# A change to a kernel

A Trainium2 kernel in raw Bass. Each change is traced through the code before it is run; then its result is given, and at the end why.

## The inputs

From the reference program:

~~~python
D_MODEL = 1024
BATCH = 1
SEQ = 256
DEPTH = 1
DEC_BATCH = 8
DEC_SEQ = 16
PAST_LEN = 128
CHUNK = 64
D_MIX = D_MODEL
D_RET = D_MIX // 2
D_CONV = D_MIX - D_RET
N_RET_HEADS = 4
HEAD_DIM = D_RET // N_RET_HEADS
CONV_W = 3
N_EXPERTS = 32
TOP_K = 4
D_FF = D_MODEL
SWIGLU_LIMIT = 7.0
SWIGLU_ALPHA = 1.702
ROPE_BASE = 10000.0
LN_EPS = 1e-5
GN_EPS = 1e-5
MOE_BLOCK = 128
DEEPNORM_ALPHA = (2.0 * DEPTH) ** 0.25
DEEPNORM_BETA = (8.0 * DEPTH) ** -0.25
D_IN_PROJ = 4 * D_RET + 3 * D_CONV
kernel_name = "hybrid_retention_shortconv_moe_step"
_drawn_inputs = setup_inputs
def setup_inputs(seed: int = 0) -> dict:
    key = jax.random.key(seed)
    ks = jax.random.split(key, 24)
    f32 = jnp.float32
    nrm = lambda k, shape, scale: jax.random.normal(k, shape, f32) * scale
    return {
        "x_prompt": nrm(ks[0], (BATCH, SEQ, D_MODEL), 1.0),
        "x_sample": nrm(ks[1], (DEC_BATCH, DEC_SEQ, D_MODEL), 1.0),
        "state_retention": nrm(ks[2], (DEPTH, DEC_BATCH, N_RET_HEADS, HEAD_DIM, HEAD_DIM), 0.3),
        "state_conv": nrm(ks[3], (DEPTH, DEC_BATCH, CONV_W - 1, D_CONV), 1.0),
        "w_in": nrm(ks[4], (DEPTH, D_MODEL, D_IN_PROJ), D_MODEL ** -0.5),
        "beta_ret": 1.0 + nrm(ks[5], (DEPTH, D_RET), 0.02),
        "beta_conv": 1.0 + nrm(ks[6], (DEPTH, D_CONV), 0.02),
        "conv_w": nrm(ks[7], (DEPTH, CONV_W, D_CONV), CONV_W ** -0.5),
        "conv_b": nrm(ks[8], (DEPTH, D_CONV), 0.02),
        "w_out": nrm(ks[9], (DEPTH, D_MIX, D_MODEL), D_MIX ** -0.5 * DEEPNORM_BETA),
        "ln1_g": 1.0 + nrm(ks[10], (DEPTH, D_MODEL), 0.02),
        "ln1_b": nrm(ks[11], (DEPTH, D_MODEL), 0.02),
        "w_router": nrm(ks[12], (DEPTH, D_MODEL, N_EXPERTS), D_MODEL ** -0.5),
        "b_router": nrm(ks[13], (DEPTH, N_EXPERTS), 0.01),
        "w_gu": nrm(ks[14], (DEPTH, N_EXPERTS, D_MODEL, 2 * D_FF), D_MODEL ** -0.5),
        "b_gu": nrm(ks[15], (DEPTH, N_EXPERTS, 2 * D_FF), 0.01),
        "w_down": nrm(ks[16], (DEPTH, N_EXPERTS, D_FF, D_MODEL), D_FF ** -0.5 * DEEPNORM_BETA),
        "b_down": nrm(ks[17], (DEPTH, N_EXPERTS, D_MODEL), 0.01),
        "ln2_g": 1.0 + nrm(ks[18], (DEPTH, D_MODEL), 0.02),
        "ln2_b": nrm(ks[19], (DEPTH, D_MODEL), 0.02),
    }
def setup_inputs(seed=0):
    import zlib
    import numpy as np
    out = dict(_drawn_inputs(seed))
    spreads = {}
    factors = {'beta_ret': 4.618,
     'beta_conv': 3.648,
     'conv_b': 3.727,
     'b_router': 3.477,
     'b_gu': 8.0,
     'b_down': 8.0,
     'ln2_g': 2.895,
     'ln2_b': 2.841}
    for name, (base, spread) in spreads.items():
        noise = np.random.default_rng([zlib.crc32(name.encode()), seed]).standard_normal(out[name].shape)
        drawn = base * np.exp(spread * noise) if base else spread * noise
        out[name] = __import__('jax').numpy.asarray(drawn.astype(out[name].dtype))
    for name, factor in factors.items():
        out[name] = (out[name] * factor).astype(out[name].dtype)
    return out
~~~

## The kernel

This version passes the check below. Parts that the changes do not touch are left out, as marked.

~~~python
import math
from contextlib import ExitStack
import numpy as np
import concourse.bass as bass
from concourse import mybir
F32 = mybir.dt.float32
BF16 = mybir.dt.bfloat16
F32R = mybir.dt.float32r
I32 = mybir.dt.int32
U32 = mybir.dt.uint32
ALU = mybir.AluOpType
ACT = mybir.ActivationFunctionType
AXX = mybir.AxisListType.X
D = 1024
KC = D // 128
# ... lines 16 to 21 left out
H, HD = 4, 128
# ... lines 23 to 27 left out
FF = 1024
# ... lines 29 to 33 left out
SLOTS = 64
MORE = T // SLOTS - 1
OV = (T * TOPK) // (SLOTS + 1) + 1
OV += -OV % 4
NB = E + OV
RING = 12
# ... lines 40 to 42 left out
IN_PIECES = 2 * len(IN_COLS)
PARTS = 2
OUT_PIECES = 4
HIGH_ROOMS = ((None, 6), (0, 1))
MIX_PIECES = IN_PIECES + OUT_PIECES
GU_PIECES, DN_PIECES = 8, 4
PAIR_PIECES = 2 * (GU_PIECES + DN_PIECES)
GU_RUN, DN_RUN = 2, 4
GU_UNITS, DN_UNITS = GU_RUN, DN_RUN // 2
# ... lines 52 to 55 left out
ASIDE_PAIRS = 3
# ... lines 57 to 59 left out
ZW = CW - 2
C_ID, C_IOTA, C_TRI, C_BM, C_TRIR, C_EC, C_SEL, C_OV, C_THR, C_HALF = np.cumsum(
    [0, 128, 1 + SLOTS, 128, 8, 96, 1, 32, OV, MORE]).tolist()
C_W = C_HALF + OV // 4
# ... lines 64 to 100 left out
def build(nc, x_tok, x_t, s_ret, conv_in, w_in, w_out, chan, beta_ret, ln1, ln2, w_router, b_router,
# ... lines 102 to 104 left out
    with es:
# ... lines 106 to 120 left out
        lnp = sb("lnp", [128, 2, D])
        cst = sb("cst", [128, C_W])
        biasp = sb("biasp", [3 * E, 3 * D], BF16)
# ... lines 124 to 135 left out
        ident = cst[:, C_ID:C_ID + 128]
        banks = es.enter_context(nc.psum_tensor("bank", [128, 8, 512], F32))
        bank = [banks[:, i, :] for i in range(8)]
# ... lines 139 to 185 left out
        half = carve(2 + OV // 4)[0:1, :]
        hflat = hid[:, :, :].rearrange("p a b -> p (a b)")
        x_landed = hflat.rearrange("p (k t) -> p k t", k=KC)
        scores = hflat[:, 0:H * 512].rearrange("p (h n) -> p h n", h=H)
        qmask = hflat[:, H * 512:H * 512 + 1024]
# ... lines 191 to 197 stand in the diff
            words = math.prod(shape)
            small[0] += words
            assert small[0] <= NT * NB
# ... lines 201 to 207 stand in the diff
        mixed_hi = x_hi
        mix.close()
        with ExitStack() as early:
            early_rooms = sb("early_rooms", [128, len(EARLY), PW], ctx=early)
# ... lines 212 to 214 left out
        act_t = sb("act_t", [128, 2, 4, 128])
# ... lines 216 to 218 left out
        gate_c = sb("gate_c", [128, 512])
        up_c = sb("up_c", [128, 512])
# ... lines 221 to 225 left out
        sel_down = sb("sel_down", [3 * E, 2, SLOTS], BF16)
# ... lines 227 to 242 left out
        last_low_full = sem("last_low_full")
        piece_used = sem("piece_used")
        first_in = [sem(f"first_in{k}") for k in range(4)]
        xt_in, x_in, cst_in, mcst_in, st_in = map(sem, ("xt_in", "x_in", "cst_in", "mcst_in", "st_in"))
        chan_in, bias_in, ln1_in, ln2_in, router_in = map(sem, ("chan_in", "bias_in", "ln1_in", "ln2_in", "router_in"))
        rows_stored, retp_stored = sem("rows_stored"), sem("retp_stored")
        rets_stored = [sem(f"rets_stored{h}") for h in range(H)]
        dve_step = sem("dve_step")
# ... lines 251 to 265 left out
        mix_mm, ln_var, ln_rstd, h_raw = map(sem, ("mix_mm", "ln_var", "ln_rstd", "h_raw"))
# ... lines 267 to 281 left out
        gathered, xg_ready, gt_mm, gt_ready = map(sem, ("gathered", "xg_ready", "gt_mm", "gt_ready"))
        gate_ready, sig_ready, up_ready, prod_ready, act_ready = map(
            sem, ("gate_ready", "sig_ready", "up_ready", "prod_ready", "act_ready"))
        act_tr, act_t_ready, out_ready = map(sem, ("act_tr", "act_t_ready", "out_ready"))
        oo_hi_ready, oo_lo_ready = sem("oo_hi_ready"), sem("oo_lo_ready")
# ... lines 287 to 295 stand in the diff
        def mixer_room(i):
            return PARTS + (i - MIX_PIECES) % (RING - PARTS)
        def room(n):
            return ring[:, n, :] if n < RING else old_rooms[:, n - RING, :]
        def out_words(n, c):
            return mixer_room(IN_PIECES + 2 * n + c // 4), slice((c % 4) * 512, (c % 4 + 1) * 512)
# ... lines 302 to 307 left out
        def rooms(n, units):
            r = ring[:, n:n + units, :] if n < RING else old_rooms[:, n - RING:n - RING + units, :]
            return r.rearrange("p a b -> p (a b)")
        mixer_fills = [sum(mixer_room(i) == n for i in range(1, MIX_PIECES)) if n < RING else 0 for n in range(WIDE)]
# ... lines 312 to 334 left out
        def tok_done(eng, group, t):
            if t < NT - 1:
                eng.wait_ge(tok_mm, (NT - 1) * group + t + 1)
            else:
                eng.wait_ge(piece_used, 2 * (group + 1))
        def chan_done(eng, group, c):
            if c < CT - 1:
                eng.wait_ge(chan_mm, (CT - 1) * (group - 4) + c + 1)
            else:
                eng.wait_ge(piece_used, 2 * (group + 1))
        block = es.enter_context(nc.Block())
        @block.sync
        def _(sp):
# ... lines 348 to 359 left out
            def mixer_piece(i):
                if i >= RING - PARTS:
                    sp.wait_ge(piece_used, i - (RING - PARTS) + 1)
                dst, src = in_piece(i) if i < IN_PIECES else out_piece(i)
                sp.dma_start(dst, src).then_inc(slot_full[mixer_room(i)], 16)
            def load_biases():
                for n in range(3):
                    sp.dma_start(bias32[E * n:E * (n + 1), 0:2 * FF], b_gu).then_inc(bias_in, 16)
                    sp.dma_start(bias32[E * n:E * (n + 1), 2 * FF:], b_down).then_inc(bias_in, 16)
            def load_mixer_tables():
                sp.dma_start(cst[:, :], consts).then_inc(cst_in, 16)
# ... lines 371 to 417 left out
            def room_used(g, units):
                sp.wait_ge(piece_used, MIX_PIECES + 1 + max(unit_of[m - WIDE] for m in range(g, g + units)))
            def aside_pieces(pair, ea, eb):
# ... lines 421 to 425 left out
                for j, units in cycled[:ahead] + aside + cycled[ahead:]:
                    if j == LATE[0]:
                        sp.wait_ge(piece_used, used + LATE[0] + (1 if pair == 1 else 2))
# ... lines 429 to 431 left out
                    elif j == LATE[2]:
                        k = (LATE[2] - LATE[0]) * 256
                        rows = w_down[bass.ds(ea, 1), k:k + 128 * DN_RUN, :].rearrange("e (p k) n -> p e (k n)", p=128)
                        for n, dst in ((0, last_old), (1, in_lnp)):
                            sp.wait_ge(piece_used, used + LATE[n + (1 if pair == 1 else 2)] + 1)
# ... lines 437 to 445 left out
            def pair_pieces(first, ea, eb, odd, early=False):
                for j, units in runs:
# ... lines 448 to 450 left out
                    else:
                        sp.wait_ge(piece_used, first + (j + units - WIDE))
                    if odd and j == PAIR_PIECES - DN_UNITS:
                        k = (DN_PIECES - DN_UNITS) * 256
                        rows = w_down[bass.ds(eb, 1), k:k + 128 * DN_RUN, :].rearrange("e (p k) n -> p e (k n)", p=128)
                        for n, landed in enumerate((last_low_full, slot_full[g % WIDE])):
# ... lines 457 to 460 left out
            free = RING - OUT_PIECES
            def first_room(g):
                expert_piece(piece_of[g], 0, 1, room(g % WIDE)).then_inc(slot_full[g % WIDE], 16)
# ... lines 464 to 473 stand in the diff
            sp.wait_ge(rets_stored[H - 1], 16)
# ... lines 475 to 480 stand in the diff
            first_room(RING)
            first_room(RING + 1)
            sp.wait_ge(piece_used, IN_PIECES + 2)
            for n in HIGH_ROOMS[0][1:] + (free, free + 1):
                first_room(n)
            sp.wait_ge(piece_used, IN_PIECES + 3)
            first_room(HIGH_ROOMS[1][0])
            first_room(free + 2)
            sp.wait_ge(piece_used, MIX_PIECES)
            first_room(HIGH_ROOMS[1][1])
            first_room(free + 3)
# ... lines 492 to 496 left out
            for g in range(WIDE, FIRST_FILLS):
                sp.wait_ge(piece_used, MIX_PIECES + piece_of[g - WIDE] + 1)
# ... lines 499 to 501 left out
            for a in range(2):
                pair = ASIDE_PAIRS + 1 + a
# ... lines 504 to 508 left out
            twos = sp.value_load(ntab[0:1, 0:1], min_val=E // 4 - 1, max_val=NB // 4 - 1)
# ... lines 510 to 521 left out
        def _(pe):
# ... lines 523 to 543 left out
            def proj(group, tiles, done, operands, bank_free=None, between=None):
                for i in (2 * group, 2 * group + 1):
                    for h in range(2):
                        if between and (i % 2, h) in between:
                            between[i % 2, h]()
                        for t, mm in products(i, h, tiles, operands, bank_free):
                            if t == tiles - 1:
                                mm.then_inc(piece_used if h else half_used, 1)
                            elif h and i % 2:
                                mm.then_inc(done, 1)
# ... lines 554 to 567 left out
            for i, h in ((0, 1), (1, 0), (1, 1)):
                for t, mm in products(i, h, NT, lambda t, x, w: (bank[t][:, :], x[:, t * 128:(t + 1) * 128], w)):
                    if t == NT - 1:
                        mm.then_inc(piece_used if h else half_used, 1)
# ... lines 572 to 817 left out
            def run_room(j, units, odd):
                return rooms(pair_fill(j, odd) % WIDE, units)
            def run_landed(j, units, turn, odd):
                if type(turn) is tuple:
                    g = aside_fill(turn[0], j)
                    pe.wait_ge(slot_full[g % WIDE], 16 * run_landings(g)[0])
                    return rooms(g % WIDE, units)
                g = pair_fill(j, odd)
                once, per_turn = run_landings(g)
                pe.wait_ge(slot_full[g % WIDE], 16 * per_turn * turn + 16 * once)
                return rooms(g % WIDE, units)
            def side_landed(pair, j):
                pe.wait_ge(side_again[j], 16 * pair)
# ... lines 831 to 838 left out
            def gate_up(a, turn, odd, between):
                for c in range(KC):
# ... lines 841 to 848 left out
                    for n in range(2):
                        for hf in range(2):
                            col = n * FF + hf * 512
# ... lines 852 to 854 left out
                    mm.then_inc(piece_used, 1)
            def down(a, turn, odd, between):
                b = down_banks[a]
                for hf in range(2):
                    pe.matmul(bank[b][64 * hf:64 * hf + 64, :], sel_down[:, a, :],
                              biasp[:, 2 * FF + hf * 512:2 * FF + (hf + 1) * 512], start=True, stop=False)
                for c in range(KC):
                    if c in between:
                        between[c]()
                    j = 2 * GU_PIECES + DN_PIECES * a + c // 2
                    if type(turn) is tuple and j in LATE:
                        run = DN_RUN if j < LATE[2] else 2
                    else:
                        run = 2 if turn is None else DN_RUN
                    if c % run == 0:
                        if type(turn) is tuple and j in LATE:
                            w = side_landed(turn[0], j)
                        else:
                            if odd and j == PAIR_PIECES - DN_UNITS:
                                pe.wait_ge(last_low_full, 16 * turn + 16)
                                w = run_room(j, DN_UNITS, odd)
                            else:
                                w = landed(j) if turn is None else run_landed(j, DN_UNITS, turn, odd)
                        w = w.rearrange("p (k n) -> p k n", n=D)
                    if odd and a and c == KC - 2:
                        run_landed(PAIR_PIECES - DN_UNITS, DN_UNITS, turn, odd)
                    for hf in range(2):
                        mm = pe.matmul(bank[b][64 * hf:64 * hf + 64, :],
                                       act_t[:, a, c % 4, 64 * (c // 4):64 * (c // 4) + 64],
# ... lines 884 to 889 stand in the diff
                    for hf in range(2):
                        for t in range(NT):
                            pe.matmul(bank[6 + e][64 * hf:64 * hf + 64, 0:4], onehot[:, t, 64 * e:64 * e + 64],
                                      late_tab[:, t, :], start=(t == 0), stop=(t == NT - 1))
                for hf in range(2):
                    for t in range(NT):
# ... lines 896 to 901 stand in the diff
                for t in range(NT):
                    for hf in range(2):
                        mm = pe.matmul(bank[6 + e][64 * hf:64 * hf + 64, :], onehot[:, t, 64 * e:64 * e + 64],
                                       xy[:, t, hf * 512:(hf + 1) * 512], start=(t == 0), stop=(t == NT - 1))
                mm.then_inc(late_pe, 1)
            def last_norm_rows(n, p):
                if n == 0:
                    pe.wait_ge(ln2_in, 16)
                    pe.wait_ge(gate_ready, 2 * p + 1)
                    pe.wait_ge(up_ready, 2 * p + 1)
# ... lines 912 to 925 stand in the diff
                for hf in range(2):
                    r = slice(64 * hf, 64 * hf + 64)
                    mm = pe.matmul(bank[0][r, :], late_same[r, :], late_out[r, :], start=True, stop=True)
                mm.then_inc(late_pe, 1)
                late_stats(0)
            def upper_and_combine(p):
                pe.wait_ge(xg_ready, 2 * p)
# ... lines 933 to 943 left out
                if then_gates is not None:
                    pe.wait_ge(onehot_ready, 2 * then_gates + 1)
                    gates()
# ... lines 947 to 955 stand in the diff
                if not first:
                    pe.wait_ge(xg_ready, 2 * p - 1)
                gate_up(0, turn, odd, {c: lambda c=c: pe.wait_ge(first_xg_v if c >= 4 else first_xg, c % 4 + 1)
                                       for c in range(KC)} if first else
                        {4: lambda: upper_and_combine(p), 6: lambda: combine_and_slots(p)} if last else
                        {4: lambda: upper_and_combine(p), 6: lambda: combine(p - 1, range(NT, 2 * NT), p)})
                if first:
                    pe.wait_ge(onehot_ready, 1)
                    gates()
                    count()
                if not first:
# ... lines 967 to 974 stand in the diff
                down(0, turn, odd, {4: lambda: transpose_act(1, p, 2 if first else DN_RUN)}
                     | ({2: overflow_tables} if first else {}))
                if not first and not last:
# ... lines 978 to 984 stand in the diff
                    pe.wait_ge(onehot_ready, 2 * p + 2)
                    gather()
                if last:
                    late_stats(1)
            pair(None)
            for n in range(1, ASIDE_PAIRS + 1):
                pair((n,))
            less = (ASIDE_PAIRS + 3) // 2
            twos = pe.value_load(ntab[0:1, 1:2], min_val=E // 4 - less, max_val=NB // 4 - less)
# ... lines 994 to 1000 stand in the diff
            for k in range(4):
                act.dma_start(x_landed[:, k, :], x_t[k * 128:(k + 1) * 128, :]).then_inc(first_in[k], 16)
            act.dma_start(mcst[:, :], mconsts).then_inc(mcst_in, 16)
            def high_parts(*halves):
                for n in halves:
                    i, h = n // 2, n % 2
                    if i:
                        mixer_wait(act, i)
                        if h:
                            act.wait_ge(piece_used, i)
                            act.wait_ge(w_lo_ready, n - 2)
                        elif i > 1:
# ... lines 1013 to 1015 left out
                    act.copy(w_parts[:, n % PARTS, 0, :], w).then_inc(w_hi_ready, 1)
            for k in range(KC):
# ... lines 1018 to 1021 left out
                act.copy(x_hi[:, k, :], x_landed[:, k, :]).then_inc(x_hi_ready, 1)
# ... lines 1023 to 1029 left out
            for t in range(NT):
                tok_done(act, 3, t)
                act.copy(vv[:, t, :], bank[3 + t][:, :]).then_inc(v_out, 1)
# ... lines 1033 to 1040 left out
            for c in range(CT):
                chan_done(act, 4, c)
                act.copy(z[:, c, 0:T], bank[chan_banks[c]][:, 0:T]).then_inc(c_out, 1)
            def out_high_parts(n, chunks):
                for c in chunks:
# ... lines 1046 to 1048 left out
                    act.copy(out_hi(n, c), room(r)[:, o]).then_inc(out_hi_ready, 1)
# ... lines 1050 to 1060 left out
            act.copy(kk[:, 0, :], bank[3][:, :]).then_inc(stp_out, 1)
# ... lines 1062 to 1077 left out
            act.wait_ge(piece_used, IN_PIECES - 1)
            out_high_parts(0, range(4, KC))
            act.wait_ge(chan_in, 64)
            for h, b in enumerate((0, 3, 2, 1)):
# ... lines 1082 to 1085 left out
                act.copy(mixed_hi[:, h, :], qkt[:, h, :]).then_inc(mixed_hi_ready, 1)
            act.wait_ge(piece_used, IN_PIECES)
            act.dma_start(xy[:, :, :], x_tok.rearrange("(t p) n -> p t n", p=128)).then_inc(x_in, 16)
            for c in range(CT):
                act.wait_ge(conv_ready, c + 1)
                act.copy(mixed_hi[:, H + c, :], qkt[:, H + c, :]).then_inc(mixed_hi_ready, 1)
            out_high_parts(1, range(KC))
            act.wait_ge(piece_used, IN_PIECES + 2)
            for n in range(2):
                act.dma_start(lnp[:, n, :], ln1[n:n + 1, :].to_broadcast([128, D])).then_inc(ln1_in, 16)
# ... lines 1096 to 1120 left out
            def copy_gates(n):
                act.wait_ge(gt_mm, n)
                act.copy(gt[:, :], bank[5][:, 0:T])
                for a in range(2):
                    r = slice(64 * a, 64 * a + 64)
                    act.copy(gate_s[r, :], bank[5][r, T + a:T + a + 1]).then_inc(gt_ready, 1)
# ... lines 1127 to 1129 left out
                act.activation(oo_hi[:, hf, :], oo_raw[:, hf, :], ACT.Copy, scale=gate_s[:, 0:1]).then_inc(oo_hi_ready, 1)
            def activations(p, a):
                act.wait_ge(gate_ready, 2 * p + a + 1)
                act.activation(sig[:, :], gate_c[:, :], ACT.Sigmoid, scale=SIG).then_inc(sig_ready, 1)
# ... lines 1134 to 1144 stand in the diff
                        act.copy(tr[:, 1, :], bank[7][0:E, 0:T]).then_inc(r_t_out, 1)
                for a in range(2):
                    act.wait_ge(piece_used, PAIR_PIECES * p + MIX_PIECES + 2 * GU_PIECES + DN_PIECES * (a + 1))
                    for hf in range(2):
                        act.copy(oo_raw[64 * a:64 * a + 64, hf, :],
                                 bank[down_banks[a]][64 * hf:64 * hf + 64, :]).then_inc(out_ready, 1)
                        if a:
                            high_outputs(p, hf)
                    if a == (1 if first else 0):
                        for i in range(2):
# ... lines 1155 to 1180 stand in the diff
                ins.then_inc(late_act, 1)
                activations(p, 1)
                copy_act_t(p, 1)
                act.wait_ge(late_act, act_values)
                act.wait_ge(piece_used, PAIR_PIECES * p + MIX_PIECES + 2 * GU_PIECES + DN_PIECES)
                act.activation(late_out, bank[down_banks[0]][:, :], ACT.Copy, scale=late_val[:, 0, 2:3])\
                    .then_inc(late_act, 1)
# ... lines 1188 to 1195 stand in the diff
            pool.memset(minus_half[:, :], -0.5).then_inc(pool_ready, 1)
            pool.wait_ge(pool_ready, 1)
            def low_parts(*halves):
                for n in halves:
# ... lines 1200 to 1202 left out
                    pool.tensor_tensor(w_parts[:, n % PARTS, 1, :], w, w_parts[:, n % PARTS, 0, :].bitcast(F32),
# ... lines 1204 to 1206 left out
            pool.wait_ge(piece_used, 1)
            pool.memset(qmask, 0.0).then_inc(pool_ready, 1)
            low_parts(*range(8, 23))
            def v_streams(i):
                pool.tensor_tensor(tmp[:, i, :], vv[:, 2, :], cst[:, C_BM + i:C_BM + i + 1].to_broadcast([128, DR]),
                                   ALU.mult).then_inc(vm_ready, 1)
# ... lines 1213 to 1228 left out
            for n in range(2):
                pool.tensor_tensor(wr_parts[:, :, n, :], wr[:, :, :], ln1_t[:, n, :].unsqueeze(2)
                                   .to_broadcast([128, KC, E]), ALU.mult).then_inc(wr_ready, 1)
# ... lines 1232 to 1240 left out
            pool.wait_ge(late_dve, dve_index)
            pool.wait_ge(rows_stored, 16 * (NT + 1))
            for e, done in enumerate((late_sum, up_c[:, :])):
                pool.wait_ge(late_dve, dve_rows[e])
# ... lines 1245 to 1247 left out
        def _(dve):
            chain = [0]
            def link(ins):
                chain[0] += 1
                ins.then_inc(dve_step, 1)
                dve.wait_ge(dve_step, chain[0])
# ... lines 1254 to 1259 left out
            for n, (dst, b) in enumerate(((qo, 0), (qo, 1), (qo, 2), (kk, 3), (kk, 4), (kk, 5))):
# ... lines 1261 to 1271 left out
                for s in range(2):
                    ins = dve.tensor_tensor(ps[:, :, s, :], src[:, :, 1 - s, :], sin.to_broadcast([128, H, 64]), ALU.mult)
                link(ins)
                dve.tensor_tensor(out[:, :, 0, :], pc[:, :, 0, :], ps[:, :, 0, :], ALU.subtract)
                ins = dve.tensor_tensor(out[:, :, 1, :], pc[:, :, 1, :], ps[:, :, 1, :], ALU.add)
                ins.then_inc(rotated, 1)
                dve.wait_ge(rotated, n + 1)
            for t in range(NT):
                dve.wait_ge(g_sig, t + 1)
                dve.tensor_tensor(gg[:, t, :], gg[:, t, :], bank[t][:, :], ALU.mult).then_inc(g_out, 1)
            dve.wait_ge(bias_in, 96)
            link(dve.tensor_copy(biasp[:, :], bias32))
            for n in (1, 2):
                for m in range(n, 3):
                    r = slice(E * m, E * (m + 1))
                    ins = dve.tensor_tensor(bias32[r, :], bias32[r, :], biasp[r, :], ALU.subtract)
                    link(ins)
                    ins = dve.tensor_copy(biasp[r, :], bias32[r, :])
                    if n < m:
                        link(ins)
            ins.then_inc(bias_split, 1)
# ... lines 1293 to 1298 left out
            def q_slabs(h):
# ... lines 1300 to 1302 left out
                dve.tensor_tensor(for_b, qT[:, h, SEQ:].rearrange("p (j r i) -> p j r i", r=2, i=STEP),
                                  mcst[:, M_QD + h * STEP:M_QD + (h + 1) * STEP].unsqueeze(1).unsqueeze(1)
                                  .to_broadcast([128, STREAMS // 2, 2, STEP]), ALU.mult).then_inc(qm_ready, 1)
# ... lines 1306 to 1314 left out
            for t in range(NT):
                ins = dve.tensor_tensor(kk[:, t, :].rearrange("p (h d) -> p h d", h=H),
# ... lines 1317 to 1319 left out
            ins.then_inc(kd_ready, 1)
# ... lines 1321 to 1327 left out
            for t in range(NT):
                for h in range(H):
                    ins = dve.bn_stats(gst[:, t, h, :], bank[t][:, h * 128:(h + 1) * 128])
                link(ins)
                for h in range(H):
                    ins = dve.bn_aggr(gmv[:, t, h, :], gst[:, t, h, :])
                link(ins)
                dve.tensor_scalar_add(gve[:, t, :], gmv[:, t, :, 1], EPS).then_inc(gn_var, 1)
            for t in range(NT):
                dve.wait_ge(gn_rstd, t + 1)
                for h in range(H):
                    ins = dve.tensor_scalar(qo[:, t, h * 128:(h + 1) * 128], bank[t][:, h * 128:(h + 1) * 128],
# ... lines 1340 to 1368 left out
            for tap in (1, 2):
                if tap > 1:
                    link(ins)
                for c in range(CT):
                    ins = dve.scalar_tensor_tensor(z[:, c, :], u[:, c, tap:tap + ZW], chn[:, c, tap:tap + 1],
# ... lines 1374 to 1395 left out
            def residual(t, n):
# ... lines 1397 to 1404 left out
                ins = dve.bn_stats(stat[:, t, n, :], hid[:, t, o])
# ... lines 1406 to 1423 left out
            def gain_and_offset():
                dve.wait_ge(ln1_in, 32)
                for t in range(NT):
                    ins = dve.tensor_tensor(hid[:, t, :], hid[:, t, :], lnp[:, 0, :], ALU.mult)
                link(ins)
                for t in range(NT):
                    dve.tensor_tensor(hid[:, t, :], hid[:, t, :], lnp[:, 1, :], ALU.add).then_inc(h_ready, 1)
            iota = cst[:, C_IOTA:C_IOTA + E]
            def choose(t):
                dve.wait_ge(logit_mm, t + 1)
                dve.scalar_tensor_tensor(lg[:, t, :], bank[(5, 6, 5)[t]][:, 0:E], rstd[:, t:t + 1], lg[:, t, :],
                                         ALU.mult, ALU.add).then_inc(lg_out, 1)
                dve.wait_ge(lg_out, t + 1)
                link(dve.max(m8[:, t, :], lg[:, t, :]))
                dve.tensor_scalar(nm1[:, t:t + 1], m8[:, t, 0:1], -1.0, None, ALU.mult).then_inc(nm_ready, 1)
                link(dve.max_index(ix8[:, t, :], m8[:, t, :], lg[:, t, :]))
                for k in range(TOPK):
                    ins = dve.tensor_scalar(picks[:, k, :], iota, ix8[:, t, k:k + 1], None, ALU.is_equal)
# ... lines 1442 to 1462 left out
            def rows_of(n):
                dve.tensor_copy(sel[:, :, :], sel_all[:, bass.ds(2 * n, 2)].unsqueeze(2)
                                .to_broadcast([3 * E, 2, SLOTS])).then_inc(sel_ready, 1)
            def down_rows_of(n):
                dve.tensor_copy(sel_down[:, :, :], sel_all[:, bass.ds(2 * n, 2)].unsqueeze(2)
                                .to_broadcast([3 * E, 2, SLOTS])).then_inc(sel_down_ready, 1)
# ... lines 1469 to 1496 left out
            for c in range(4, KC):
                dve.tensor_scalar(xg[:, c, :], bank[7][:, (c - 4) * 128:(c - 3) * 128], ln1_t[:, 0, c:c + 1],
                                  ln1_t[:, 1, c:c + 1], ALU.mult, ALU.add).then_inc(first_xg_v, 1)
# ... lines 1500 to 1505 left out
            dve.tensor_copy(m3[:, 1:3, :], m3[:, 0:1, :].to_broadcast([128, 2, E])).then_inc(counts_in, 1)
# ... lines 1507 to 1531 left out
            def tables():
# ... lines 1533 to 1546 left out
            def low_outputs(p):
                dve.wait_ge(gt_ready, 2 * p + 2)
                for hf in range(2):
                    dve.wait_ge(out_ready, 4 * p + 3 + hf)
                    dve.wait_ge(oo_hi_ready, 2 * p + hf + 1)
                    dve.scalar_tensor_tensor(oo_lo[:, hf, :], oo_raw[:, hf, :], gate_s[:, 0:1],
                                             oo_hi[:, hf, :].bitcast(F32), ALU.mult, ALU.subtract).then_inc(oo_lo_ready, 1)
            def add_outputs(p, first):
                for i in range(2 * NT):
                    t, hf = i // 2, i % 2
                    o = slice(hf * 512, (hf + 1) * 512)
                    dve.wait_ge(comb_mm, 6 * p + i + 1)
                    if first:
                        dve.wait_ge(h_ready, NT)
                        dve.scalar_tensor_tensor(xy[:, t, o], hid[:, t, o], ALPHA, bank[comb_banks[i]][:, :],
                                                 ALU.mult, ALU.add).then_inc(y_added, 1)
                    else:
                        dve.tensor_tensor(xy[:, t, o], xy[:, t, o], bank[comb_banks[i]][:, :], ALU.add)\
                            .then_inc(y_added, 1)
# ... lines 1566 to 1572 stand in the diff
                                            ALU.mult, ALU.add)
                link(ins)
                dve.scalar_tensor_tensor(late_tab[:, :, 0], late_in, FAR, late_tab[:, :, 1], ALU.mult, ALU.add)
                dve.tensor_scalar(late_half, cst[:, C_EC:C_EC + 1], 63.5, FAR, ALU.is_gt, ALU.add)
                link(dve.tensor_copy(late_tab[:, :, 2:4], gate_2[:, :, :]))
                dve.sem_inc(late_dve, 1)
            def row_norm(t):
                for n in range(2):
                    ins = dve.bn_stats(stat[:, t, n, :], xy[:, t, n * 512:(n + 1) * 512])
                link(ins)
                row_stats(t, NT + t + 1)
            def norm_early(t):
                dve.wait_ge(late_act, act_gain)
                for n in range(2):
                    o = slice(n * 512, (n + 1) * 512)
                    dve.scalar_tensor_tensor(xy[:, t, o], xy[:, t, o], mv[:, t, 0:1], lnp[:, 0, o],
                                             ALU.subtract, ALU.mult).then_inc(y_centred, 1)
                dve.wait_ge(ln_rstd, NT + t + 1)
                dve.wait_ge(late_act, act_offset)
                for n in range(2):
                    o = slice(n * 512, (n + 1) * 512)
                    dve.wait_ge(y_centred, 2 * t + n + 1)
                    dve.scalar_tensor_tensor(xy[:, t, o], xy[:, t, o], rstd[:, t:t + 1], lnp[:, 1, o],
                                             ALU.mult, ALU.add).then_inc(y_done, 1)
            def row_index():
                dve.wait_ge(late_act, act_values)
# ... lines 1599 to 1609 stand in the diff
                dve.scalar_tensor_tensor(done, s, late_rstd[:, e:e + 1], late_gb[:, 1, :], ALU.mult, ALU.add)\
# ... lines 1611 to 1626 stand in the diff
                if not first:
                    add_outputs(p - 1, second)
                if last:
                    dve.wait_ge(y_added, 6 * p)
                    for t in range(NT):
                        row_norm(t)
                if first:
# ... lines 1634 to 1636 left out
                for a in range(2):
                    n = 2 * p + a + 1
                    dve.wait_ge(piece_used, PAIR_PIECES * p + MIX_PIECES + GU_PIECES * (a + 1))
                    dve.tensor_scalar(gate_c[:, :], bank[2 * a][:, :], LIMIT, None, ALU.min).then_inc(gate_ready, 1)
                    dve.tensor_scalar(up_c[:, :], bank[2 * a + 1][:, :], LIMIT, -LIMIT, ALU.min, ALU.max)\
# ... lines 1642 to 1648 left out
                    dve.tensor_tensor(act_h[:, a, :], up_c[:, :], sig[:, :], ALU.mult).then_inc(act_ready, 1)
                    if a == 0:
# ... lines 1651 to 1654 left out
                        if last:
                            dve.wait_ge(late_pe, pe_rows[1])
# ... lines 1657 to 1671 left out
            last_pair = 2 * dve.value_load(ntab[0:1, 0:1], min_val=E // 4 - 1, max_val=NB // 4 - 1) + 1
# ... lines 1673 to 1707 left out
~~~

## The check

Each version is built for the chip and then run in the instruction-level simulator with its race detector on. The run must end, and the outputs must be finite and agree with the reference within bounds. A version can fail by a data race, a semaphore race, a deadlock, NaN or inf, wrong values, a read of memory that it has not written, or a refusal by the build. The simulator fills memory that was never written with NaN and refuses most reads of bytes that still belong to an earlier tile.

## Change 1, to the kernel above

~~~diff
--- before.py
+++ after.py
@@ -191,7 +191,6 @@
         late_x = [hflat[:, n * 512:(n + 1) * 512] for n in range(2)]
         late_gb = hflat[:, 1024:2048].rearrange("p (n k) -> p n k", n=2)
         late_out, late_sum = hflat[:, 2048:2560], hflat[:, 2560:3072]
-        late_ones = hflat[0:1, 2560:2688]
         late_small = rank_all[:, :, :].rearrange("p t n -> p (t n)")
         small = [0]
         def late(*shape):
@@ -201,7 +200,7 @@
             v = late_small[:, small[0] - words:small[0]]
             return v if len(shape) == 1 else v.rearrange("p (a b) -> p a b", a=shape[0])
         late_same, late_tab, late_val = late(SLOTS), late(NT, 4), late(2, 4)
-        late_stat, late_mv, late_ve, late_rstd = late(2, 6), late(2, 2), late(2), late(2)
+        late_stat, late_mv, late_ve, late_rstd = late(2, 12), late(2, 2), late(2), late(2)
         late_half, late_in = late(1), late(NT)
         dm = lnp[:, :, :].rearrange("p a b -> p (a b)")
         qT, kT = qkt[:, 0:H, :], qkt[:, H:2 * H, :]
@@ -287,9 +286,10 @@
         comb_mm, y_added = sem("comb_mm"), sem("y_added")
         y_centred, y_done = sem("y_centred"), sem("y_done")
         late_pe, late_act, late_dve, late_stored = map(sem, ("late_pe", "late_act", "late_dve", "late_stored"))
-        pe_slots, pe_gain, pe_rows, pe_offset, pe_cross, pe_moments = 1, (2, 3), (4, 5), (6, 7), 8, (9, 10)
-        act_values, act_gain, act_rows, act_offset, act_split, act_scaled = 1, 2, (3, 4), 5, 6, 7
+        pe_gain, pe_offset, pe_slots, pe_rows, pe_cross, pe_half, pe_moments = (1, 2), (3, 4), 5, (6, 7), 8, 10, (9, 11)
+        act_gain, act_offset, act_values, act_rows, act_split, act_scaled = 1, 2, 3, (4, 5), 6, 7
         dve_table, dve_index, dve_stats, dve_rows = 1, 2, (3, 5), (4, 6)
+        last_banks = (5, 7)
         down_banks = (4, 5)
         chan_banks = (4, 5, 7, 6)
         comb_banks = (2, 3, 4, 2, 3, 4)
@@ -464,10 +464,10 @@
             def first_side(j):
                 expert_piece(j, 0, 1, side[j]).then_inc(side_full[j], 16)
             late_rooms = HIGH_ROOMS[0][1:] + HIGH_ROOMS[1]
-            for n in range(PARTS, free):
-                if n not in late_rooms:
-                    sp.wait_ge(piece_used, MIX_PIECES - RING + n + 1)
-                    first_room(n)
+            mixer_rooms = [n for n in range(PARTS, free) if n not in late_rooms]
+            for n in mixer_rooms[:-1]:
+                sp.wait_ge(piece_used, MIX_PIECES - RING + n + 1)
+                first_room(n)
             for h in range(H - 1):
                 sp.wait_ge(rets_stored[h], 16)
             first_room(RING + 2)
@@ -475,6 +475,8 @@
             sp.wait_ge(retp_stored, 16)
             first_room(RING + 3)
             first_side(LATE[1])
+            sp.wait_ge(piece_used, MIX_PIECES - RING + mixer_rooms[-1] + 1)
+            first_room(mixer_rooms[-1])
             sp.wait_ge(o_t_out, H)
             first_side(LATE[0])
             sp.wait_ge(conv_ready, CT)
@@ -884,6 +886,41 @@
                                        w[:, c % run, hf * 512:(hf + 1) * 512], start=False, stop=(c == KC - 1))
                     if c % 2 == 1:
                         mm.then_inc(piece_used, 1)
+            def last_down(turn):
+                for q in range(2):
+                    for hf in range(2):
+                        pe.matmul(bank[last_banks[q]][64 * hf:64 * hf + 64, 0:256], sel_down[:, 1, :],
+                                  biasp[:, 2 * FF + hf * 512 + q * 256:2 * FF + hf * 512 + q * 256 + 256],
+                                  start=True, stop=False)
+                for c in range(KC):
+                    if c == 4:
+                        late_cross()
+                    j = PAIR_PIECES - DN_PIECES + c // 2
+                    if c == 0:
+                        w = run_landed(j, DN_UNITS, turn, True)
+                    elif c == DN_RUN:
+                        pe.wait_ge(last_low_full, 16 * turn + 16)
+                        w = run_room(j, DN_UNITS, True)
+                    if c % DN_RUN == 0:
+                        w = w.rearrange("p (k n) -> p k n", n=D)
+                    if c == KC - 2:
+                        run_landed(PAIR_PIECES - DN_UNITS, DN_UNITS, turn, True)
+                    if c == KC - 2:
+                        order = [(k, q) for q in range(2) for k in (c, c + 1)]
+                    elif c < KC - 2:
+                        order = [(c, q) for q in range(2)]
+                    else:
+                        order = []
+                    for k, q in order:
+                        for hf in range(2):
+                            col = hf * 512 + q * 256
+                            mm = pe.matmul(bank[last_banks[q]][64 * hf:64 * hf + 64, 0:256],
+                                           act_t[:, 1, k % 4, 64 * (k // 4):64 * (k // 4) + 64],
+                                           w[:, k % DN_RUN, col:col + 256], start=False, stop=(k == KC - 1))
+                        if (k, q) == (KC - 1, 0):
+                            mm.then_inc(late_pe, 1)
+                    if c % 2 == 1:
+                        mm.then_inc(piece_used, 1)
             def late_slots():
                 pe.wait_ge(late_dve, dve_table)
                 for e in range(2):
@@ -896,6 +933,7 @@
                         mm = pe.matmul(bank[5][64 * hf:64 * hf + 64, 0:SLOTS], onehot[:, t, 0:64],
                                        onehot[:, t, 64:128], start=(t == 0), stop=(t == NT - 1))
                 mm.then_inc(late_pe, 1)
+            row_ones = cst[0:1, C_IOTA + 1:C_IOTA + 2].to_broadcast([1, 128])
             def late_rows(e):
                 if e == 0:
                     pe.wait_ge(late_act, act_values)
@@ -912,14 +950,15 @@
                 else:
                     pe.wait_ge(late_act, act_gain)
                 for hf in range(2):
-                    pe.matmul(bank[hf][:, :], late_ones, lnp[0:1, n, hf * 512:(hf + 1) * 512], start=True, stop=True)\
+                    pe.matmul(bank[hf][:, :], row_ones, lnp[0:1, n, hf * 512:(hf + 1) * 512], start=True, stop=True)\
                         .then_inc(late_pe, 1)
             def late_stats(e):
                 pe.wait_ge(late_dve, dve_stats[e])
+                w = 6 * (1 + e)
                 for half in range(2):
                     for hf in range(2):
-                        mm = pe.matmul(bank[1 + e][64 * hf:64 * hf + 64, 6 * half:6 * half + 6],
-                                       ident[:, 64 * half:64 * half + 64], late_stat[:, e, :], start=True, stop=True)
+                        mm = pe.matmul(bank[1 + e][64 * hf:64 * hf + 64, w * half:w * half + w],
+                                       ident[:, 64 * half:64 * half + 64], late_stat[:, e, 0:w], start=True, stop=True)
                 mm.then_inc(late_pe, 1)
             def late_cross():
                 pe.wait_ge(late_act, act_scaled)
@@ -947,9 +986,11 @@
             def combine_and_slots(p):
                 combine(p - 1, range(NT, 2 * NT))
                 late_slots()
-            def pair(turn, odd=False, last=False):
+            def pair(turn, odd=False, tables=False, last=False):
                 first = turn is None
                 p = 0 if first else turn[0] if type(turn) is tuple else 2 * turn + ASIDE_PAIRS + (2 if odd else 1)
+                if last:
+                    pe.wait_ge(late_act, act_offset)
                 if not first:
                     pe.wait_ge(sel_ready, p + 1)
                     gate_up_bias(0)
@@ -967,8 +1008,8 @@
                     pe.wait_ge(y_added, 6 * p)
                 gate_up_bias(1)
                 gate_up(1, turn, odd, {4: lambda: transpose_act(0, p, 2 if first else DN_RUN)}
-                        | ({2: lambda: last_norm_rows(0, p), 3: lambda: late_rows(0), 5: lambda: late_rows(1),
-                            6: lambda: last_norm_rows(1, p)} if last else {})
+                        | ({1: lambda: late_rows(0), 2: lambda: late_rows(1)} if last else {})
+                        | ({2: lambda: last_norm_rows(0, p), 6: lambda: last_norm_rows(1, p)} if tables else {})
                         | ({2: count_before, 6: by_expert} if first else {}))
                 pe.wait_ge(act_t_ready, 2 * p + 1)
                 pe.wait_ge(sel_down_ready, p + 1)
@@ -978,7 +1019,10 @@
                     pe.wait_ge(onehot_ready, 2 * p + 2)
                     gather()
                 pe.wait_ge(act_t_ready, 2 * p + 2)
-                down(1, turn, odd, {4: late_cross} if last else {})
+                if last:
+                    last_down(turn)
+                else:
+                    down(1, turn, odd, {})
                 if first:
                     pe.wait_ge(tab_ready, 1)
                     pe.wait_ge(h_ready, NT)
@@ -994,7 +1038,7 @@
             with pe.Fori(0, twos) as turn:
                 pair(turn, odd=False)
                 pair(turn, odd=True)
-            pair(twos, odd=False)
+            pair(twos, odd=False, tables=True)
             pair(twos, odd=True, last=True)
         @block.scalar
         def _(act):
@@ -1134,11 +1178,22 @@
             def copy_act_t(p, a):
                 act.wait_ge(act_tr, 2 * p + a + 1)
                 act.copy(act_t[:, a, :, :].rearrange("p k n -> p (k n)"), bank[5][:, :]).then_inc(act_t_ready, 1)
-            def pair(p, first=False):
+            def norm_tables(n):
+                for hf in range(2):
+                    act.wait_ge(late_pe, (pe_gain, pe_offset)[n][hf])
+                    ins = act.copy(lnp[:, n, hf * 512:(hf + 1) * 512], bank[hf][:, :])
+                ins.then_inc(late_act, 1)
+            def pair(p, first=False, tables=False):
+                if tables:
+                    act.dma_start(lnp[0:1, :, :], ln2.rearrange("(a n) d -> a n d", a=1)).then_inc(ln2_in, 16)
                 copy_gates(p + 1)
                 for a in range(2):
                     activations(p, a)
+                    if tables and a == 0:
+                        norm_tables(0)
                     copy_act_t(p, a)
+                    if tables and a == 0:
+                        norm_tables(1)
                     if first and a == 0:
                         act.wait_ge(r_t, 1)
                         act.copy(tr[:, 0, :], bank[6][0:E, 0:T]).then_inc(r_t_out, 1)
@@ -1155,26 +1210,18 @@
                             act.wait_ge(gathered if i else gathered_low, p + 1)
                             act.copy(xg[:, 4 * i:4 * i + 4, :].rearrange("p k n -> p (k n)"), bank[6 + i][:, :])\
                                 .then_inc(xg_ready, 1)
-            def norm_tables(n):
-                for hf in range(2):
-                    act.wait_ge(late_pe, (pe_gain, pe_offset)[n][hf])
-                    ins = act.copy(lnp[:, n, hf * 512:(hf + 1) * 512], bank[hf][:, :])
-                ins.then_inc(late_act, 1)
             def last_pair_of(p):
-                act.dma_start(lnp[0:1, :, :], ln2.rearrange("(a n) d -> a n d", a=1)).then_inc(ln2_in, 16)
                 act.wait_ge(late_pe, pe_slots)
                 for e in range(2):
                     act.copy(late_val[:, e, :], bank[6 + e][:, 0:4])
                 act.copy(late_same, bank[5][:, 0:SLOTS]).then_inc(late_act, 1)
                 activations(p, 0)
-                norm_tables(0)
-                copy_act_t(p, 0)
+                act.wait_ge(xg_ready, 2 * p)
                 for e in range(2):
                     act.wait_ge(late_pe, pe_rows[e])
                     act.copy(late_x[e], bank[6 + e][:, :]).then_inc(late_act, 1)
-                norm_tables(1)
+                copy_act_t(p, 0)
                 act.wait_ge(late_act, act_offset)
-                act.wait_ge(xg_ready, 2 * p)
                 for hf in range(2):
                     r = slice(64 * hf, 64 * hf + 64)
                     ins = act.copy(late_gb[r, :, :], lnp[r, :, hf * 512:(hf + 1) * 512])
@@ -1188,8 +1235,9 @@
             pair(0, first=True)
             act.wait_ge(tab_ready, 1)
             last_pair = 2 * act.value_load(ntab[0:1, 0:1], min_val=E // 4 - 1, max_val=NB // 4 - 1) + 1
-            with act.Fori(1, last_pair) as p:
+            with act.Fori(1, last_pair - 1) as p:
                 pair(p)
+            pair(last_pair - 1, tables=True)
             last_pair_of(last_pair)
         @block.gpsimd
         def _(pool):
@@ -1566,7 +1614,6 @@
             def late_tables(p):
                 dve.wait_ge(onehot_ready, 2 * p + 1)
                 dve.wait_ge(xg_ready, 2 * p)
-                dve.memset(late_ones, 1.0)
                 link(dve.reduce_sum(late_in, onehot[:, :, 64:128], AXX))
                 for t in range(NT):
                     ins = dve.tensor_scalar(late_tab[:, t, 1:2], cst[:, C_EC:C_EC + 1], 2.0, 256.0 * t - FAR,
@@ -1599,11 +1646,10 @@
                 for e in range(2):
                     ins = dve.tensor_tensor(late_idx[:, e:e + 1], late_val[:, e, e:e + 1], late_half, ALU.add)
                 ins.then_inc(late_dve, 1)
-            def late_moments(e, s):
-                dve.bn_stats(late_stat[:, e, :], s).then_inc(late_dve, 1)
-            def late_norm(e, s, done):
+            def late_norm(e, done):
+                s = bank[(6, 3)[e]][:, :]
                 dve.wait_ge(late_pe, pe_moments[e])
-                link(dve.bn_aggr(late_mv[:, e, :], bank[1 + e][:, 0:12]))
+                link(dve.bn_aggr(late_mv[:, e, :], bank[1 + e][:, 0:12 * (1 + e)]))
                 dve.tensor_scalar_add(late_ve[:, e:e + 1], late_mv[:, e, 1:2], EPS).then_inc(ln_var, 1)
                 link(dve.scalar_tensor_tensor(s, s, late_mv[:, e, 0:1], late_gb[:, 0, :], ALU.subtract, ALU.mult))
                 dve.wait_ge(ln_rstd, 2 * NT + e + 1)
@@ -1611,16 +1657,22 @@
                     .then_inc(late_dve, 1)
             def late_outputs(p):
                 dve.wait_ge(late_act, act_scaled)
-                link(dve.tensor_tensor(late_sum, late_out, late_x[0], ALU.add))
-                late_moments(0, late_sum)
+                link(dve.tensor_tensor(bank[6][:, :], late_out, late_x[0], ALU.add))
+                dve.bn_stats(late_stat[:, 0, 0:6], bank[6][:, :]).then_inc(late_dve, 1)
                 dve.wait_ge(late_pe, pe_cross)
                 link(dve.tensor_tensor(late_x[1], late_x[1], bank[0][:, :], ALU.add))
-                late_norm(0, late_sum, late_sum)
-                dve.wait_ge(piece_used, PAIR_PIECES * p + MIX_PIECES + PAIR_PIECES)
-                link(dve.scalar_tensor_tensor(gate_c[:, :], bank[down_banks[1]][:, :], late_val[:, 1, 3:4], late_x[1],
-                                              ALU.mult, ALU.add))
-                late_moments(1, gate_c[:, :])
-                late_norm(1, gate_c[:, :], up_c[:, :])
+                late_norm(0, late_sum)
+                for q in range(2):
+                    o = slice(256 * q, 256 * q + 256)
+                    if q == 0:
+                        dve.wait_ge(late_pe, pe_half)
+                    else:
+                        dve.wait_ge(piece_used, PAIR_PIECES * p + MIX_PIECES + PAIR_PIECES)
+                    link(dve.scalar_tensor_tensor(bank[3][:, o], bank[last_banks[q]][:, 0:256], late_val[:, 1, 3:4],
+                                                  late_x[1][:, o], ALU.mult, ALU.add))
+                    ins = dve.bn_stats(late_stat[:, 1, 6 * q:6 * q + 6], bank[3][:, o])
+                ins.then_inc(late_dve, 1)
+                late_norm(1, up_c[:, :])
             def pair(p, first=False, second=False, last=False):
                 if last:
                     late_tables(p)
~~~

### Trace

1. Hunks in order.
 - `late_ones` (hflat 2560:2688) is dropped.
 - `late_stat` grows from (2,6) to (2,12) in `late_small`.
 - `late_pe` and `late_act` are renumbered; `pe_half` and `last_banks = (5, 7)` are new.
 - SP delays `first_room(7)` behind the store waits.
 - New PE `last_down` uses banks 5 and 7.
 - `row_ones` comes from `cst`.
 - `late_stats` takes width 6 or 12, into banks 1 and 2.
 - PE waits for `act_offset` at the start of the last pair; table rows move to the pair before it; `late_rows` run at c = 1, 2.
 - ACT moves the ln2 DMA and `norm_tables` one pair earlier and peels its loop.
 - DVE puts its sums in banks 6 and 3 and its statistics in halves.

2. Small storage. NT = 3 and OV = 1536//65+1 = 24, so NB = 56 and the limit is 168. The words are 64+12+8+24+4+2+2+1+3 = 120, up from 108. Words 108..119 of `rank_all` now hold late data. The first late write is by `late_tables`, after `onehot_ready >= 2p+1`, the last pair's one-hot. No later pair needs ranks. This fits.

3. Pair numbers. With the table value 7, DVE and ACT have `last_pair` = 15. ACT runs 0, then 1..13, then 14 with tables, then 15. PE has twos = 5: turns 0..4 give p = 4..13, the even tail gives 10+3+1 = 14, the odd tail 15. Both engines put the tables in pair 14.

4. `late_pe`, in PE issue order. Pair 14, `gate_up(1)`: c=2 gives 1, 2 and c=6 gives 3, 4. Pair 15: `late_slots` 5, `late_rows` 6 and 7, then in `last_down` at c=4 the cross 8 and `late_stats(0)` 9, then (k,q)=(7,0) 10, then `late_stats(1)` 11. The constants say the same. `late_act`: gain 1, offset 2, values 3, rows 4 and 5, split 6, scaled 7. They agree. `late_dve`: table 1, index 2, stats 3, rows 4, stats 5, rows 6. They agree.

5. Can the ln2 DMA hit live bytes in `lnp`? Its uses as weight room (`in_lnp`) belong to pairs 0..3. ACT reaches pair 14 after waiting for `piece_used` of pair 13's second down, which is past those reads. The ln1 reads belong to pair 0. Closed.

6. Pair 14, banks 0 and 1. `last_norm_rows(0)` waits for `gate_ready`, `up_ready >= 2p+1`, so DVE has read both banks. ACT copies after counts 1 and 2. The offset rows wait for `act_gain`. ACT then does `copy_act_t(p,0)`, fed by the transpose at c=4, before it needs counts 3 and 4 from c=6, so no cycle forms. The next writer of the banks is the last pair's `gate_up_bias(0)`, which follows `pe.wait_ge(late_act, act_offset)`. Closed.

7. `row_ones`: is it 1.0 and written? `iota = cst[:, C_IOTA:C_IOTA + E]` is compared with indices from `max_index`, so its second column is 1. `cst` also holds `ident`, long used by PE. The operand is fp32, one partition, 128 columns of step 0, against fp32 `lnp[0:1]`. The partition comes from dim 0 and the repeat is an element step, which fits the operand encoding. It stands.

8. SP move. `late_rooms` = (6, 0, 1), so `mixer_rooms` = [2,3,4,5,7]. Room 7 keeps its own `piece_used` threshold and its fill count. The added predecessors are stores of retention state, `first_room(RING + 2)`, `first_room(RING + 3)` and `first_side(LATE[1])`. Could such a store need room 7's expert piece? That piece feeds pair 0 only, after the mixer. No cycle.

9. Last pair, earlier rows. `late_rows(0)` at c=1 waits for `act_values` = 3, given by ACT after slots 5; this also frees banks 6, 7 and 5. `xy` is settled by `pe.wait_ge(y_added, 6 * p)`. DVE's early norm still waits for `pe_rows[1]` = 7. ACT copies banks 6 and 7 before `copy_act_t(p, 0)`; PE issues rows at 1, 2 and the transpose at 4, so ACT's waits are met in order.

10. `last_down` weights. c=0 has j = 24-4 = 20; c=4 has j = 22 = PAIR_PIECES-DN_UNITS, waiting for `last_low_full`. The upper half is awaited at c=6 before k=6 (w index 2) and k=7 (index 3). Middle trip c=5 uses index 1 of the low half. `piece_used` increments at c=1, 3, 5, 7; at 7 the list is empty and `mm` is the (7,1) product with hf=1, not incremented before. That makes four, as in `down`.

11. Accumulation groups. Each q has its own bank, each hf its own pair of quadrants, and each region starts once with the bias. The Trainium skill's PSUM page clears bits by bank and written quadrant, so no group clears another. The bias columns 2*FF+hf*512+q*256 match the weight columns.

12. Is bank 7 free when the bias lands? ACT's read for `late_x[1]` precedes its copies of `act_t`, and PE waits for `act_t_ready >= 2p+2`. The PSUM page calls ScalarE's queue strict FIFO. The same wait frees bank 5 after the second transpose copy. Bank 6 is written by DVE after `act_scaled`, past ACT's copy of it.

13. DVE halves. q=0 waits for 10, after (6,0) and (7,0) with both hf; PE then writes only bank 7 while DVE reads bank 5, so no bank is shared. q=1 waits for all of `piece_used`. Output goes to bank 3, DVE's own earlier read, with no later PE writer there. Each operation has one PSUM tensor input, the other in SBUF, and writes fp32, all legal. `link` orders each product before `bn_stats`.

14. Statistics. e=1 writes 12 words, and the two `ident` halves bring them to columns 0:12 and 12:24 of bank 2; `bn_aggr` reads 24, four sets from the two 256-column pieces of each half row. e=0 keeps 12 words in bank 1. The in-place norms in banks 6 and 3 have linked dependencies. `late_sum` and `up_c` are written last, before the counts 4 and 6 that Pool awaits.

15. Waits at c=4: `late_cross` needs 7, which ACT gives after first down; `late_stats(0)` needs DVE 3, which needs only 7. No cycle.

16. Weighing: no count, bank or byte fails. The riskiest new access is DVE's read of bank 5 during PE's tail; it is closed by the increment at `(KC - 1, 0)` with q=1 in bank 7. The left-out lines use the constants by name where seen. The forecast is a pass.

Verdict before the run: it passes the check (chance of passing: 83 in 100).

### Result

The version passed the check. It also gave the right result on a Trainium2 chip.

## Why change 1 passed

A near version failed with a data race:

~~~text
RaceCondition: Single-core race (core 0)
WRITE(bank) without proper synchronization with prior op READ(bank) which is DVE instruction #613, but this WRITE is only synchronized with DVE instructions through #612.
[cut]
~~~

From that version to this one:

~~~diff
--- before.py
+++ after.py
@@ -1648,5 +1648,5 @@
                 ins.then_inc(late_dve, 1)
             def late_norm(e, done):
-                s = bank[6][:, :]
+                s = bank[(6, 3)[e]][:, :]
                 dve.wait_ge(late_pe, pe_moments[e])
                 link(dve.bn_aggr(late_mv[:, e, :], bank[1 + e][:, 0:12 * (1 + e)]))
@@ -1669,7 +1669,7 @@
                     else:
                         dve.wait_ge(piece_used, PAIR_PIECES * p + MIX_PIECES + PAIR_PIECES)
-                    link(dve.scalar_tensor_tensor(bank[6][:, o], bank[last_banks[q]][:, 0:256], late_val[:, 1, 3:4],
+                    link(dve.scalar_tensor_tensor(bank[3][:, o], bank[last_banks[q]][:, 0:256], late_val[:, 1, 3:4],
                                                   late_x[1][:, o], ALU.mult, ALU.add))
-                    ins = dve.bn_stats(late_stat[:, 1, 6 * q:6 * q + 6], bank[6][:, o])
+                    ins = dve.bn_stats(late_stat[:, 1, 6 * q:6 * q + 6], bank[3][:, o])
                 ins.then_inc(late_dve, 1)
                 late_norm(1, up_c[:, :])
~~~

The tightest place is DVE moving from the first group's norm to the second's. `late_norm(0, late_sum)` ends with a `scalar_tensor_tensor` that reads `s`, which is bank 6. It carries a `late_dve` increment but no `link`, and DVE does not wait on it before the next products. The q = 0 wait, `dve.wait_ge(late_pe, pe_half)`, concerns PE's half product and does not cover that read.

This version is sound because the next product writes `bank[3][:, o]` and `s = bank[(6, 3)[e]][:, :]` gives the second group its own bank. No write to bank 6 follows the unwaited read.

In the near version the product wrote `bank[6][:, o]`. The message reports a bank WRITE synchronized with DVE only through #612 against a READ by #613. Likely #612 is the linked in-place product, #613 the final read of bank 6, and the write the q = 0 product; the message names only the reader.

The rule comes from the message: a later DVE write to bytes that an earlier DVE instruction reads needs a wait or an explicit drain that covers that read. The Trainium skill's VectorE page measures same-engine read-after-write. The race version on a chip: not run. In bank 3 the halves are disjoint columns, and the wait for `pe_moments[1]` = 11 orders the in-place product after both `bn_stats`.

The trace in hindsight. The forecast was right. Steps 13 and 14 come nearest: they place the second output in bank 3 and note the `link` on the in-place products. Neither looks at the unlinked last read of bank 6, and step 16 names DVE's read of bank 5 during PE's tail, which writes bank 7, as the riskiest access instead.

Step 13 is false in "Each operation has one PSUM tensor input": `dve.tensor_tensor(bank[6][:, :], late_out, late_x[0], ALU.add)` has none, both inputs being in SBUF, and `bn_stats` has no second input.

The recounts hold: 120 words of 168, `late_pe` to 11, `late_act` to 7, `late_dve` to 6. Step 5 on `in_lnp` and step 8 on the retention stores rest partly on left-out lines. The pass settles both for this run.

To carry over. When a DVE result moves to a PSUM bank that DVE itself used before, find the last DVE read of the bytes to be written there and check that a wait or an explicit drain covers it before the new write, or that the banks or columns differ.
